# A change to a kernel

A Trainium2 kernel in Tile. Each change is traced through the code before it is run; then its result is given, and at the end why.

## The inputs

From the reference program:

~~~python
D_MODEL = 1024
BATCH = 1
SEQ = 512
DEPTH = 2
HEAD_DIM = 64
ATTN_SCALE = HEAD_DIM ** -0.5
ROPE_THETA = 10000.0
Q_BLOCK = 128
NEG_INF = -1e30
NORM_EPS = 1e-6
A_HEADS = D_MODEL // (4 * HEAD_DIM)
A_KV_HEADS = max(1, A_HEADS // 2)
A_WINDOW = 128
B_HEADS = D_MODEL // (4 * HEAD_DIM)
B_KV_HEADS = 1
CMP_STRIDE = 16
CMP_LEN = 2 * CMP_STRIDE
CMP_HIDDEN = 4 * HEAD_DIM
SLC_LEN = 64
SLC_TOPK = 16
NSA_WINDOW = 512
SLC_FORCED_SCORE = 1e9
C_HEAD_DIM = 128
C_HEADS = D_MODEL // (2 * C_HEAD_DIM)
CONV_WIDTH = 4
GDN_CHUNK = 64
D_FF_RAW = -(-8 * D_MODEL // 3)
D_FF = -(-D_FF_RAW // 256) * 256
A_Q = A_HEADS * HEAD_DIM
A_KV = A_KV_HEADS * HEAD_DIM
B_Q = B_HEADS * HEAD_DIM
B_KV = B_KV_HEADS * HEAD_DIM
B_GATES = 3 * B_HEADS
C_QK = C_HEADS * C_HEAD_DIM
MIX_WIDTH = A_Q + B_Q + C_QK
IN_SPLITS = (A_Q, A_KV, A_KV, B_Q, B_KV, B_KV, B_KV, B_KV, B_KV, B_KV, B_GATES, 3 * C_QK, C_QK, C_HEADS, C_HEADS)
IN_WIDTH = sum(IN_SPLITS)
_drawn_inputs = setup_inputs
def setup_inputs(seed: int = 0) -> dict:
    key = jax.random.key(seed)
    ks = jax.random.split(key, 24)
    f32 = jnp.float32
    L, D = DEPTH, D_MODEL
    cmp_in = CMP_LEN * HEAD_DIM
    def nrm(k, shape, scale):
        return jax.random.normal(k, shape, f32) * scale
    dt = jnp.exp(jax.random.uniform(ks[16], (L, C_HEADS), f32, math.log(1e-3), math.log(1e-1)))
    return {
        'x': nrm(ks[0], (BATCH, SEQ, D), 1.0),
        'c': nrm(ks[1], (BATCH, D), 1.0),
        'norm_mix': 1.0 + nrm(ks[2], (L, D), 0.1),
        'norm_ffn': 1.0 + nrm(ks[3], (L, D), 0.1),
        'ada_w': nrm(ks[4], (L, D, 6 * D), 0.5 * D ** -0.5),
        'ada_b': nrm(ks[5], (L, 6 * D), 0.01),
        'w_in': nrm(ks[6], (L, D, IN_WIDTH), D ** -0.5),
        'attn_sinks': nrm(ks[7], (L, A_HEADS), 1.0),
        'cmp_k_w1': nrm(ks[8], (L, cmp_in, CMP_HIDDEN), cmp_in ** -0.5),
        'cmp_k_w2': nrm(ks[9], (L, CMP_HIDDEN, HEAD_DIM), CMP_HIDDEN ** -0.5),
        'cmp_v_w1': nrm(ks[10], (L, cmp_in, CMP_HIDDEN), cmp_in ** -0.5),
        'cmp_v_w2': nrm(ks[11], (L, CMP_HIDDEN, HEAD_DIM), CMP_HIDDEN ** -0.5),
        'cmp_pe_k': nrm(ks[12], (L, CMP_LEN, HEAD_DIM), 0.1),
        'cmp_pe_v': nrm(ks[13], (L, CMP_LEN, HEAD_DIM), 0.1),
        'gdn_conv_w': nrm(ks[14], (L, CONV_WIDTH, 3 * C_QK), CONV_WIDTH ** -0.5),
        'gdn_A_log': jnp.log(jax.random.uniform(ks[15], (L, C_HEADS), f32, 1.0, 16.0)),
        'gdn_dt_bias': dt + jnp.log(-jnp.expm1(-dt)),
        'gdn_norm': 1.0 + nrm(ks[17], (L, C_HEAD_DIM), 0.1),
        'w_out': nrm(ks[18], (L, MIX_WIDTH, D), MIX_WIDTH ** -0.5),
        'w_gate_up': nrm(ks[19], (L, D, 2 * D_FF), D ** -0.5),
        'w_down': nrm(ks[20], (L, D_FF, D), D_FF ** -0.5),
        'final_norm': 1.0 + nrm(ks[21], (D,), 0.1),
    }
def setup_inputs(seed=0):
    import zlib
    import numpy as np
    out = dict(_drawn_inputs(seed))
    spreads = {}
    factors = {'ada_b': 3.952,
     'attn_sinks': 33.305,
     'cmp_k_w1': 5.295,
     'cmp_k_w2': 5.023,
     'cmp_pe_k': 8.0,
     'cmp_pe_v': 8.0,
     'gdn_A_log': 3.808,
     'gdn_norm': 3.222}
    for name, (base, spread) in spreads.items():
        noise = np.random.default_rng([zlib.crc32(name.encode()), seed]).standard_normal(out[name].shape)
        drawn = base * np.exp(spread * noise) if base else spread * noise
        out[name] = jnp.asarray(drawn.astype(out[name].dtype))
    for name, factor in factors.items():
        out[name] = (out[name] * factor).astype(out[name].dtype)
    return out
~~~

## The kernel

This version passes the check below. Parts that the changes do not touch are left out, as marked.

~~~python
from contextlib import ExitStack
import numpy as np
import concourse.bass as bass
import concourse.tile as tile
from concourse import mybir
F32 = mybir.dt.float32
F32R = mybir.dt.float32r
AF = mybir.ActivationFunctionType
OP = mybir.AluOpType
AX = mybir.AxisListType
PSUM = bass.MemoryType.PSUM
D = 1024
S = 512
DEPTH = 2
NK = 8
NB = 4
NH = 4
HD = 64
CD = 128
D_FF = 2816
NF = D_FF // 128
NCMP = 31
CMPW = 32
EPS = 1e-6
NEG = -1e30
SCALE = HD ** -0.5
AQ, AK, AV, BQ, BKC, BKS, BVS, BKW, BVW, CQKV, CZ, CAB = (
    0, 256, 384, 512, 768, 896, 960, 1024, 1088, 1164, 2700, 3212)
_CONST = {}
def _consts():
# ... lines 31 to 62 left out
    at, cols = {}, 0
    for name, a in parts.items():
        at[name] = (cols, a.shape[1])
        cols += a.shape[1]
    return np.ascontiguousarray(np.concatenate(list(parts.values()), axis=1)), at
CONSTS, CONST_AT = _consts()
def trunk(ctx, tc, I, out, dbg=None):
    nc = tc.nc
    V, A, G, T = nc.vector, nc.scalar, nc.gpsimd, nc.tensor
    dbg = dbg or {}
    cp = ctx.enter_context(tc.tile_pool(name="cp", bufs=1))
    xp = ctx.enter_context(tc.tile_pool(name="xp", bufs=1))
    b8 = ctx.enter_context(tc.tile_pool(name="b8", bufs=8))
    wr = ctx.enter_context(tc.tile_pool(name="wr", bufs=2))
    wp = ctx.enter_context(tc.tile_pool(name="wp", bufs=2))
    c8 = ctx.enter_context(tc.tile_pool(name="c8", bufs=1))
    ab = ctx.enter_context(tc.tile_pool(name="ab", bufs=3))
    s2 = ctx.enter_context(tc.tile_pool(name="s2", bufs=16))
    sm = ctx.enter_context(tc.tile_pool(name="sm", bufs=1))
    ps = ctx.enter_context(tc.tile_pool(name="ps", bufs=3, space=PSUM))
    BANKS = dict(mm=2, gd=2, tp=2, po=2)
    def P(tag, name):
        return ps.tile([128, 512], F32, tag=tag, name=name, bufs=BANKS[tag])
    SLOTS = dict(u=6, acc=1, g=4, vn=1, ot=1, st=1, pt=2)
    SLOT_OF = dict(acc="acc", ssq="st", vn="vn", ot="ot", st="st", ptt="pt", ee="pt")
    for n in ("gsq", "dt", "td", "pq", "p64", "osq", "kd"):
        SLOT_OF[n] = "g"
    def S2(name, dt=F32):
        tag = SLOT_OF.get(name, "u")
        return s2.tile([128, 512], dt, tag=tag, name=name, bufs=SLOTS[tag])
    def B8(tag, name, shape=(128, 4, 512), dt=F32):
        n = int(np.prod(shape[1:]))
        t = b8.tile([128, 2048], dt, tag=tag, name=name, bufs=4 if tag == "h" else 1)
        t = t[:, :n]
        if len(shape) == 3:
            t = t.rearrange("p (a b) -> p a b", a=shape[1])
        return t
    def small(name, n, bufs=2):
        return sm.tile([128, n], F32, tag=name, name=name, bufs=bufs)
    def mm(o, l, r, start=True, stop=True):
        return T.matmul(o, l, r, start=start, stop=stop)
    def view4(t):
        return t.rearrange("p (a b) -> p a b", a=4)
    cst = cp.tile([128, CONST_AT["eye16"][0]], F32, name="cst")
    def const(name):
        a, n = CONST_AT[name]
        return cst[:, a:a + n]
    ident, ones = const("ident"), const("ones")
    nv = 113 + 8
    vrow = [S2(f"vrow{l}") for l in range(DEPTH)]
    vcol = [cp.tile([128, nv], F32, name=f"vcol{l}") for l in range(DEPTH)]
    mods = [cp.tile([128, 48], F32, name=f"mods{l}") for l in range(DEPTH)]
    na = [cp.tile([128, 8], F32, name=f"na{i}") for i in range(2 * DEPTH)]
    hsc = cp.tile([128, DEPTH, 12], F32, name="hsc")
    mhalf = cp.tile([128, 32], F32, name="mhalf")
    onesd = cp.tile([128, 2], F32, name="onesd")
    scol = cp.tile([128, 8], F32, name="scol")
    cst_ = [cp.tile([128, 128], F32, name=f"cs{j}") for j in range(2)]
    xws = [cp.tile([128, 8, 32], F32, name=f"xw{j}") for j in range(2)]
    kc = cp.tile([128, 64], F32, name="kc")
    vcb = cp.tile([128, 2, 128], F32, name="vcb")
    for t in cst_ + xws + [kc, vcb]:
        G.memset(t, 0.0)
    def rows(ap, n):
        return ap.rearrange("(r c) -> r c", c=128)[:n]
    nc.sync.dma_start(cst[:, 0:128], I["consts"][:, 0:128])
    nc.sync.dma_start(vrow[0][113:121, :128], rows(I["c"][0], 8))
    def load_vrows(l):
        v = vrow[l]
        nc.sync.dma_start(v[0:8, :128], rows(I["norm_mix"][l], 8))
        nc.sync.dma_start(v[8:16, :128], rows(I["norm_ffn"][l], 8))
        nc.sync.dma_start(v[16:64, :128], rows(I["ada_b"][l], 48))
        nc.sync.dma_start(v[64:112, :128], I["gdn_conv_w"][l].rearrange("w (r c) -> (w r) c", c=128))
        nc.sync.dma_start(v[112:113, :128], rows(I["gdn_norm"][l], 1))
    load_vrows(0)
    xin = [B8(f"q{2 + j}", f"xin{j}", (128, 2, 1024)) for j in range(2)]
    for j in range(2):
        nc.sync.dma_start(xin[j], I["x"][0, 256 * j:256 * j + 256].rearrange("(b p) c -> p b c", p=128))
    V.memset(mhalf, -0.5)
    V.memset(onesd, 1.0 / D)
    def turn_vrows(l, n):
        p = P("tp", "pv")
        T.transpose(p[:, :n], vrow[l][0:n, :128], ident[0:n, 0:n])
        V.tensor_copy(vcol[l][:, :n], p[:, :n])
    turn_vrows(0, 121)
    A.activation(scol, vcol[0][:, 113:121], AF.Silu)
    def ada_raw():
        return wr.tile([128, 4, 512], F32, tag="wraw", name="araw")
    def ada(l, m, halves=(0, 1), tile_=ada_raw, on_pe=False, eng=G):
        for half in halves:
            c0 = m * D + half * 512
            c = m * 8 + half * 4
            if not on_pe:
                acc = S2("acc")
            for piece in range(2):
                raw = tile_()
                nc.sync.dma_start(raw, I["ada_w"][l, piece * 512:piece * 512 + 512, c0:c0 + 512]
                                  .rearrange("(k p) c -> p k c", p=128))
                for kk in range(4):
                    k = piece * 4 + kk
                    if on_pe:
                        if k == 0:
                            p = P("tp", "pada")
                        for j in range(4):
                            mm(p[:, j:j + 1], raw[:, kk, j * 128:j * 128 + 128], scol[:, k:k + 1],
                               start=(k == 0 and j == 0), stop=(k == 7 and j == 3))
                    elif eng is V:
                        if k == 0:
                            V.tensor_scalar(acc, raw[:, kk], scol[:, 0:1], None, op0=OP.mult)
                        else:
                            V.scalar_tensor_tensor(acc, raw[:, kk], scol[:, k:k + 1], acc, op0=OP.mult, op1=OP.add)
                    else:
                        o = acc if k == 0 else raw[:, kk]
                        A.activation(o, raw[:, kk], AF.Copy, scale=scol[:, k:k + 1])
                        if k:
                            G.tensor_tensor(acc, acc, o, op=OP.add)
                yield
            if on_pe:
                V.tensor_add(mods[l][:, c:c + 4], p[:, 0:4], vcol[l][:, 16 + c:20 + c])
            else:
                p = P("tp", "pada")
                for j in range(4):
                    T.transpose(p[:, j * 128:j * 128 + 128], acc[:, j * 128:j * 128 + 128], ident)
                V.tensor_reduce(mods[l][:, c:c + 4], view4(p), axis=AX.X, op=OP.add)
                V.tensor_add(mods[l][:, c:c + 4], mods[l][:, c:c + 4], vcol[l][:, 16 + c:20 + c])
            if m in (1, 4):
                i = 2 * l + (m == 4)
                g = (0 if m == 1 else 8) + half * 4
                V.scalar_tensor_tensor(na[i][:, half * 4:half * 4 + 4], mods[l][:, c:c + 4], 1.0, vcol[l][:, g:g + 4],
                                       op0=OP.add, op1=OP.mult)
    def run(g):
        for _ in g:
            pass
    HALF = (slice(0, 256), slice(256, 512))
    class Norm:
        def __init__(self):
            self.ssq = S2("ssq")
        def add(self, k, sl=slice(0, 512), eng=V):
            if k == 0:
                A.activation(self.ssq[:, sl], xt[k][:, sl], AF.Square)
                return
            sq = S2("sq")
            A.activation(sq[:, sl], xt[k][:, sl], AF.Square)
            eng.tensor_tensor(self.ssq[:, sl], self.ssq[:, sl], sq[:, sl], op=OP.add)
        def finish(self, na_, b_):
            hh, hl = [], []
            for j in range(2):
                hh.append(B8("h", f"hh{j}", dt=F32R))
                hl.append(B8("h", f"hl{j}", dt=F32R))
            for i, sl in enumerate(HALF):
                p = P("tp", "pstat")
                for b in range(2):
                    mm(p[:, b:b + 1], self.ssq[:, i * 256 + b * 128:i * 256 + b * 128 + 128], onesd[:, 0:1])
                ms = small("ms", 2)
                V.tensor_scalar(ms, p[:, 0:2], EPS, None, op0=OP.add)
                rs = small("rs", 2)
                G.tensor_tensor(rs, ms, mhalf[:, 0:2], op=OP.pow)
                pb = P("po", "pbc")[:, 0:256]
                for b in range(2):
                    mm(pb[:, b * 128:b * 128 + 128], rs[:, b:b + 1].to_broadcast([128, 128]), ident)
                for k in range(NK):
                    t = S2("ht")[:, 0:256]
                    o = hh[k // 4][:, k % 4, sl]
                    bk = b_[:, k:k + 1]
                    V.scalar_tensor_tensor(t, xt[k][:, sl], na_[:, k:k + 1], pb, op0=OP.mult, op1=OP.mult)
                    A.activation(o, t, AF.Identity, bias=bk)
                    V.scalar_tensor_tensor(hl[k // 4][:, k % 4, sl], t, bk, o.bitcast(F32), op0=OP.add, op1=OP.subtract)
            return ([hh[k // 4][:, k % 4] for k in range(NK)], [hl[k // 4][:, k % 4] for k in range(NK)])
    xt = [xp.tile([128, 512], F32, name=f"x{k}") for k in range(NK)]
    for k in range(NK):
        p = P("mm", "px")
        for b in range(NB):
            T.transpose(p[:, b * 128:b * 128 + 128], xin[b // 2][:, b % 2, k * 128:k * 128 + 128], ident)
        A.activation(xt[k], p, AF.Copy)
    first = iter([("h", 0), ("h", 1), ("h", 2), ("h", 3), ("q0", 0), ("q1", 0)])
    def first_raw():
        f = next(first, None)
        return ada_raw() if f is None else B8(f[0], "araw")
    for half in range(2):
        for m in (1, 0):
            run(ada(0, m, (half,), first_raw, m == 0, V))
    norm = Norm()
    for k in range(NK):
        norm.add(k, eng=G)
    def raw_piece(w, r0, nk, c0, n):
        raw = wr.tile([128, 2048], F32, tag="wraw", name="wraw")
        v = raw[:, :nk * n].rearrange("p (k c) -> p k c", k=nk)
        nc.sync.dma_start(v, w[r0:r0 + 128 * nk, c0:c0 + n].rearrange("(k p) c -> p k c", p=128))
        return v
    def split(src, to=None):
        nk, n = src.shape[1], src.shape[2]
        if to is not None:
            hi, lo = to[:, 0], to[:, 1]
        else:
            hi, lo = (wp.tile([128, 1024], F32R, tag=t, name=t)[:, :nk * n].rearrange("p (k c) -> p k c", k=nk)
                      for t in ("whi", "wlo"))
        A.activation(hi, src, AF.Copy)
        V.tensor_tensor(lo, src, hi.bitcast(F32), op=OP.subtract)
        return hi, lo
    def product(p, w, r, c0=0, sl=slice(0, 512)):
        (wh, wl), (rh, rl) = w, r
        n = len(rh)
        for k in range(n):
            a, b = wh[:, k, c0:c0 + 128], wl[:, k, c0:c0 + 128]
            mm(p[:, sl], a, rh[k][:, sl], start=(k == 0), stop=False)
            mm(p[:, sl], a, rl[k][:, sl], start=False, stop=False)
            mm(p[:, sl], b, rh[k][:, sl], start=False, stop=(k == n - 1))
    def update(m, p, g, norm_, sl=slice(0, 512)):
        V.scalar_tensor_tensor(xt[m][:, sl], p[:, sl], g, xt[m][:, sl], op0=OP.mult, op1=OP.add)
        if norm_ is not None:
            norm_.add(m, sl)
    def late():
        nc.sync.dma_start(cst[:, 128:], I["consts"][:, 128:CONST_AT["eye16"][0]])
        for l in range(DEPTH):
            for n, name in enumerate(("attn_sinks", "gdn_A_log", "gdn_dt_bias")):
                src = I[name]
                nc.sync.dma_start(hsc[:, l, 4 * n:4 * n + 4], bass.AP(
                    tensor=src.tensor, offset=src.offset + 4 * l, ap=[[0, 128], [1, 4]]))
        load_vrows(1)
        turn_vrows(1, 113)
    def layer(l, side, norm):
        w_in = I["w_in"][l]
        vc, md = vcol[l], mods[l]
        def feed(n=1):
            for _ in range(n):
                next(side, None)
        h = norm.finish(na[2 * l], md[:, 0:8])
        wt = [[], []]
        tl = [(B8("q0", "wth", (128, 7, 276), F32R), B8("q1", "wtl", (128, 7, 276), F32R)),
              (S2("wth7", F32R)[:, :276].unsqueeze(1), S2("wtl7", F32R)[:, :276].unsqueeze(1))]
        for k0, nk, hl_, o0 in ((0, 4, 0, 0), (4, 3, 0, 4), (7, 1, 1, 0)):
            raw = wr.tile([128, 2048], F32, tag="wraw", name="rawt")[:, :nk * 276].rearrange("p (k c) -> p k c", k=nk)
            for c0, n, o in ((AV, 128, 0), (BVS, 64, 128), (BVW, 76, 192), (CAB, 8, 268)):
                nc.sync.dma_start(raw[:, :, o:o + n], w_in[128 * k0:128 * (k0 + nk), c0:c0 + n]
                                  .rearrange("(k p) c -> p k c", p=128))
            hi, lo = (t[:, o0:o0 + nk] for t in tl[hl_])
            A.activation(hi, raw, AF.Copy)
            V.tensor_tensor(lo, raw, hi.bitcast(F32), op=OP.subtract)
            for k in range(nk):
                wt[0].append(hi[:, k])
                wt[1].append(lo[:, k])
        if l == 0:
            late()
        vtok = c8.tile([128, NB, 256], F32, tag="vtok", name="vtok")
        gt = small("gt", 80, 1).rearrange("p (b c) -> p b c", b=4)
        for b in range(NB):
            p = P("mm", "pvt")[:, 0:276]
            bs = slice(b * 128, b * 128 + 128)
            for k in range(NK):
                mm(p, h[0][k][:, bs], wt[0][k], start=(k == 0), stop=False)
                mm(p, h[0][k][:, bs], wt[1][k], start=False, stop=False)
                mm(p, h[1][k][:, bs], wt[0][k], start=False, stop=(k == NK - 1))
            A.activation(vtok[:, b], p[:, 0:256], AF.Copy)
            V.tensor_copy(gt[:, b], p[:, 256:276])
        sg = small("sg", 80, 1).rearrange("p (b c) -> p b c", b=4)
# ... lines 318 to 323 left out
        V.scalar_tensor_tensor(e, xa, -1.0, xa, op0=OP.mult, op1=OP.max)
        A.activation(e, e, AF.Exp, scale=-1.0)
        z = small("spz", 16, 1)
        V.tensor_scalar(z, e, 2.0, None, op0=OP.add)
# ... lines 328 to 335 left out
        V.scalar_tensor_tensor(q, q, 1.0, z, op0=OP.add, op1=OP.mult)
        V.tensor_scalar(xa, xa, 0.0, None, op0=OP.max)
        V.scalar_tensor_tensor(xa, q, 2.0, xa, op0=OP.mult, op1=OP.add)
# ... lines 339 to 351 left out
        ckv = {n: c8.tile([128, NH, S], F32, tag=n, name=n) for n in ("ck", "cq", "cv", "cz")}
        def conv(p, n, hd):
            ti = {"cq": 0, "ck": 4, "cv": 8}[n] + hd
            cw = [vc[:, 64 + 12 * w + ti:65 + 12 * w + ti] for w in range(4)]
            acc = S2("cacc")
            A.activation(acc, p, AF.Identity, scale=cw[3])
            for s in (1, 2, 3):
                V.scalar_tensor_tensor(acc[:, s:], p[:, :S - s], cw[3 - s], acc[:, s:], op0=OP.mult, op1=OP.add)
            if n != "cv":
                A.activation(ckv[n][:, hd], acc, AF.Silu)
                return
            A.activation(acc, acc, AF.Silu)
            p = P("gd", "pt")
            for c in range(NB):
                T.transpose(p[:, c * 128:c * 128 + 128], acc[:, c * 128:c * 128 + 128], ident)
            V.tensor_tensor(ckv[n][:, :, hd * 128:hd * 128 + 128], view4(p),
                            beta[:, :, hd:hd + 1].to_broadcast([128, 4, 128]), op=OP.mult)
        def pair(c0, then):
            raw = raw_piece(w_in, 0, NK, c0, 256)
            for j in range(2):
                w = split(raw[:, :, j * 128:j * 128 + 128])
                p = P("mm", "pj")
                product(p, w, h)
                then(p, j)
        def convs(n, off):
            for j in range(2):
                pair(CQKV + off + 256 * j, lambda p, i: conv(p, n, 2 * j + i))
                feed()
# ... lines 380 to 383 left out
        def turn(src, c):
            p = P("gd", "pt")
            for hd in range(NH):
                T.transpose(p[:, hd * 128:hd * 128 + 128], src[:, hd, c * 128:c * 128 + 128], ident)
            return p
        def sumsq(p, dst, junk):
            A.activation(junk, p, AF.Square)
            V.tensor_reduce(dst, view4(junk), axis=AX.X, op=OP.add)
        for c in range(NB):
            p = turn(ck, c)
            j = S2("gsq")
            sumsq(p, ss[:, 4 * c:4 * c + 4], j)
            p = turn(cq, c)
            j = S2("gsq")
            sumsq(p, ss[:, 16 + 4 * c:20 + 4 * c], j)
        rr = small("rr", 32, 1)
        V.tensor_scalar(ss, ss, EPS, None, op0=OP.add)
# ... lines 401 to 412 left out
        at = B8("q1", "at", (128, 16, 128))
        qk = B8("q2", "qk", (128, 16, 128))
        for c in range(NB):
            cs = slice(c * 128, c * 128 + 128)
            p = P("tp", "pgr")
            for hd in range(NH):
                i = 4 * c + hd
                mm(p[:, hd * 128:hd * 128 + 128], gg[:, i:i + 1].to_broadcast([128, 128]), const("anc"))
            dt_ = S2("dt")
            V.tensor_tensor(view4(dt_), view4(p), const("mband")[:, 0:128].unsqueeze(1).to_broadcast([128, 4, 128]), op=OP.add)
            for hd in range(NH):
# ... lines 424 to 427 left out
            for hd in range(NH):
                i = 4 * c + hd
                mm(p[:, hd * 128:hd * 128 + 128], bneg[:, i:i + 1].to_broadcast([128, 128]), ident)
            ee = S2("ee")
            V.tensor_tensor(ee, p, dt_, op=OP.mult)
            G.tensor_tensor(view4(dt_), view4(dt_), ident.unsqueeze(1).to_broadcast([128, 4, 128]), op=OP.add)
# ... lines 434 to 451 left out
        for r in range(4):
            s = slice(32 * r, 32 * r + 32)
            V.transpose(al[s], at[s, :, s].rearrange("p m i -> p i m").unsqueeze(2).to_broadcast([32, 32, 2, 16]))
        nc.sync.dma_start(lane[:, 1024:1536], I["consts"][:, CONST_AT["eye16"][0]:])
        for j in range(31):
            n = 31 - j
            G.tensor_tensor(pr[:, :n], al[:, j + 1:, j:j + 1].to_broadcast([128, n, 16]),
                            xl[:, j:j + 1].to_broadcast([128, n, 16]), op=OP.mult)
            G.tensor_tensor(xl[:, j + 1:], xl[:, j + 1:], pr[:, :n], op=OP.add)
        td = S2("td").rearrange("p (a b) -> p a b", a=16)
        for r in range(4):
            s = slice(32 * r, 32 * r + 32)
# ... lines 464 to 467 left out
        for a in range(16):
            for b in (0, 64):
                mm(p16[b + 32:b + 64, a], at[b:b + 32, a, b + 32:b + 64], td[b:b + 32, a])
        pq = S2("pq")
        pq16 = pq.rearrange("p (a b) -> p a b", a=16)
        A.activation(pq[32:64], p[32:64], AF.Copy)
        V.tensor_copy(pq[96:128], p[96:128])
        p = P("gd", "pi2")
        p16 = p.rearrange("p (a b) -> p a b", a=16)
        for a in range(16):
            mm(p16[0:32, a], pq16[32:64, a], up[32:64, a, 32:64])
            mm(p16[32:64, a], up[32:64, a, 32:64], pq16[32:64, a])
            mm(p16[64:96, a], pq16[96:128, a], up[96:128, a, 96:128])
        A.activation(up[0:32, :, 32:64], p16[0:32], AF.Copy)
        A.activation(up[64:96, :, 96:128], p16[64:96], AF.Copy)
        t64 = lane.rearrange("p (a b) -> p a b", a=16)[0:64, :, 0:64]
        V.tensor_copy(t64[0:32, :, 0:32], td[0:32])
# ... lines 485 to 488 left out
        for j in range(2):
            p = P("gd", "pi3").rearrange("p (a b) -> p a b", a=8)
            for a in range(8):
                mm(p[64:128, a], at[0:64, 8 * j + a, 64:128], t64[:, 8 * j + a])
            p64[j] = S2("p64").rearrange("p (a b) -> p a b", a=8)
            A.activation(p64[j][64:128], p[64:128], AF.Copy)
        for j in range(2):
            p = P("gd", "pi4").rearrange("p (a b) -> p a b", a=8)
# ... lines 497 to 501 left out
        for c in range(NB):
# ... lines 503 to 505 left out
            if c < NB - 1:
                p = turn(ck, c)
                kd = S2("kd")
                V.tensor_tensor(view4(kd), view4(p), kdc[:, 4 * c:4 * c + 4].unsqueeze(2).to_broadcast([128, 4, 128]),
                                op=OP.mult)
# ... lines 511 to 519 left out
            for hd in range(NH):
                mm(p[:, hs[hd]], up[:, 4 * c + hd], r_[:, hs[hd]])
            vn = S2("vn")
            A.activation(vn, p, AF.Copy)
            ot = S2("ot")
            if c:
                p = P("gd", "pqs")
                for hd in range(NH):
                    mm(p[:, hs[hd]], cq[:, hd, cs], st[:, hs[hd]])
                for hd in range(NH):
                    i = 4 * c + hd
                    A.activation(ot[:, hs[hd]], p[:, hs[hd]], AF.Identity, scale=qsc[:, i:i + 1])
            if c < NB - 1:
                p = P("gd", "psu")
                for hd in range(NH):
                    mm(p[:, hs[hd]], kd[:, hs[hd]], vn[:, hs[hd]])
                if c == 0:
                    st = S2("st")
                    V.tensor_copy(st, p)
                else:
                    for hd in range(NH):
                        i = 4 * c + hd
# ... lines 542 to 546 left out
            for hd in range(NH):
                i = 4 * c + hd
                if c:
                    V.scalar_tensor_tensor(ot[:, hs[hd]], p[:, hs[hd]], rqs[:, i:i + 1], ot[:, hs[hd]],
                                           op0=OP.mult, op1=OP.add)
                else:
                    A.activation(ot[:, hs[hd]], p[:, hs[hd]], AF.Identity, scale=rqs[:, i:i + 1])
            j = S2("osq")
            so = small("so", 4)
            sumsq(ot, so, j)
# ... lines 557 to 563 left out
            V.scalar_tensor_tensor(view4(j), view4(p), vc[:, 112:113], cz[:, :, cs], op0=OP.mult, op1=OP.mult)
            A.activation(och[:, :, cs], view4(j), AF.Copy)
            V.tensor_tensor(ocl[:, :, cs], view4(j), och[:, :, cs].bitcast(F32), op=OP.subtract)
        def rope(p, dst):
            w = S2("sw")
            for r in range(4):
                A.activation(w[32 * r:32 * r + 32], p[32 * (r ^ 1):32 * (r ^ 1) + 32], AF.Copy)
            V.tensor_tensor(dst, p, const("cos"), op=OP.mult)
            G.tensor_tensor(w, w, const("sin"), op=OP.mult)
            V.tensor_add(dst, dst, w)
        def stack_q(src, half, dst):
            a, b = (slice(0, 64), slice(64, 128)) if half == 0 else (slice(64, 128), slice(0, 64))
            A.activation(dst[a], src[a], AF.Copy)
            V.tensor_tensor(dst[b], src[a], dst[a].bitcast(F32), op=OP.subtract)
        def stack_k(src, half, hi, lo):
            a = slice(64 * half, 64 * half + 64)
            for b in (slice(0, 64), slice(64, 128)):
                A.activation(hi[b], src[a], AF.Copy)
            for b in (slice(0, 64), slice(64, 128)):
                V.tensor_tensor(lo[b], src[a], hi[a].bitcast(F32), op=OP.subtract)
        aq, bq, bqr = (ab.tile([128, 2, 512], F32, tag="ab", name=n) for n in ("aq", "bq", "bqr"))
        kk = [c8.tile([128, 512], F32, tag=n, name=n) for n in ("kcv", "ksw")]
        kk.insert(0, None)
        akd = ab.tile([128, 2, 512], F32, tag="ab4", name="akd", bufs=1)
        def single(view, then):
            w = split(view)
            p = P("mm", "pj")
            product(p, w, h)
            then(p)
        raw = raw_piece(w_in, 0, NK, BKC, 256)
        single(raw[:, :, 0:128], lambda p: A.activation(kk[1], p, AF.Copy))
        raw2 = wr.tile([128, 2048], F32, tag="wraw", name="wraw")[:, :1024].rearrange("p (k c) -> p k c", k=8)
        V.tensor_copy(raw2[:, :, 0:64], raw[:, :, 128:192])
        nc.sync.dma_start(raw2[:, :, 64:128], w_in[:, BKW:BKW + 64].rearrange("(k p) c -> p k c", p=128))
        single(raw2, lambda p: rope(p, kk[2]))
        pe = small("pe", 128, 1)
        nc.sync.dma_start(pe[0:32, 0:64], I["cmp_pe_k"][l])
        nc.sync.dma_start(pe[0:32, 64:128], I["cmp_pe_v"][l])
        p = P("tp", "ppe")
        T.transpose(p[:, 0:32], pe[0:32], ident[0:32, 0:32])
        pet = small("pet", 32, 1)
        V.tensor_copy(pet, p[:, 0:32])
        w2 = c8.tile([128, 2, 3, 64], F32, tag="w2", name="w2")
        for j, n in ((0, "cmp_k_w2"), (1, "cmp_k_w2"), (2, "cmp_v_w2")):
            nc.sync.dma_start(w2[:, :, j], I[n][l].rearrange("(k p) c -> p k c", p=128))
        pc = [P("po", "pcmp") for _ in range(2)]
        kv = kk[1]
        for piece in range(4):
            raw = wr.tile([128, 8, 256], F32, tag="wraw", name="craw")
            for j, n in ((0, "cmp_k_w1"), (1, "cmp_v_w1")):
                nc.sync.dma_start(raw[64 * j:64 * j + 64], I[n][l, 512 * piece:512 * piece + 512]
                                  .rearrange("(a d) c -> d a c", d=64))
            xw = xws[piece % 2]
            win = bass.AP(tensor=kv.tensor, offset=kv.offset + 8 * piece, ap=[kv.ap[0], [1, 8], [16, NCMP]])
            V.tensor_tensor(xw[:, :, 0:NCMP], win,
                            pet[:, 8 * piece:8 * piece + 8].unsqueeze(2).to_broadcast([128, 8, NCMP]), op=OP.add)
            for j in range(2):
                for a in range(8):
                    g = 32 * (a % 4)
                    T.matmul(pc[j][g:g + 32, 0:256], xw[64 * j:64 * j + 64, a], raw[64 * j:64 * j + 64, a],
                             start=(piece == 0 and a < 4), stop=(piece == 3 and a >= 4), tile_position=(64 * j, g))
        hc = S2("hc").rearrange("p (a b) -> p a b", a=2)
        p = P("tp", "pct")
        for j in range(2):
            A.activation(hc[:, j], pc[j][:, 0:256], AF.Copy)
            for i in range(2):
                mm(p[:, 64 * i + 32 * j:64 * i + 32 * j + 32], hc[:, j, 128 * i:128 * i + 128], const("sel"))
# ... lines 631 to 644 left out
        def both(p, j):
            A.activation(bq[:, j], p, AF.Copy)
            rope(p, bqr[:, j])
        def rope_k(p):
            t = S2("kr")
            rope(p, t)
            for j in range(2):
                for b in range(2):
                    A.activation(akd[64 * b:64 * b + 64, j], t[64 * j:64 * j + 64], AF.Copy)
        pair(BQ, both)
        pair(AQ, lambda p, j: rope(p, aq[:, j]))
        single(raw_piece(w_in, 0, NK, AK, 128), rope_k)
        def weights_t(pts, nkb):
            p, t = P("tp", "ppt"), S2("ptt")
            res = []
            for pt in pts:
                o = len(res) * nkb
                for kb in range(nkb):
                    T.transpose(p[:, (o + kb) * 128:(o + kb) * 128 + 128], pt[:, kb * 128:kb * 128 + 128], ident)
                res.append(t[:, o * 128:(o + nkb) * 128])
            n = len(pts) * nkb * 128
            A.activation(t[:, :n], p[:, :n], AF.Copy)
            return res
        def attend(score, order, qb, k0, mask, wgt, sink=None):
            n = (qb + 1 - k0) * 128
# ... lines 670 to 672 left out
            for i, hd in enumerate(order):
                if i % pack == 0:
                    pb, tb = P("mm", "psc"), S2("sc")
                p, t = (x[:, i % pack * n:i % pack * n + n] for x in (pb, tb))
                score(p, hd, slice(qb * 128, qb * 128 + 128), slice(k0 * 128, k0 * 128 + n))
                V.tensor_tensor_reduce(t, p, mask[:, mask.shape[1] - n:], 1.0, -3e38, OP.add, OP.max, mx[:, hd:hd + 1])
                pts[hd] = t
            nm = small("nm", 4, 4)
            if sink is not None:
                V.scalar_tensor_tensor(mx, sink, 1.0 / SCALE, mx, op0=OP.mult, op1=OP.max)
            V.tensor_scalar(nm, mx, -SCALE, None, op0=OP.mult)
            for hd in range(NH):
                A.activation(pts[hd], pts[hd], AF.Exp, bias=nm[:, hd:hd + 1], scale=SCALE,
                             accum_out=lsum[:, hd:hd + 1])
            if sink is not None:
                es = small("es", 4, 4)
                V.tensor_add(es, sink, nm)
                A.activation(es, es, AF.Exp)
                V.tensor_add(lsum, lsum, es)
            V.reciprocal(lsum, lsum)
            if wgt is not None:
                V.tensor_mul(lsum, lsum, wgt)
            for hd in range(NH):
                (V, G)[hd % 2].tensor_scalar(pts[hd], pts[hd], lsum[:, hd:hd + 1], None, op0=OP.mult)
            return pts
        def emit_o(po, j0, qb):
            v = po[:, 0:256].rearrange("p (a b) -> p a b", a=2)
            o = (slice(None), slice(j0, j0 + 2), slice(qb * 128, qb * 128 + 128))
            A.activation(abh[o], v, AF.Copy)
            V.tensor_tensor(abl[o], v, abh[o].bitcast(F32), op=OP.subtract)
        def mix_values(po, pts, nkb, val, start, stop):
            for j2 in range(2):
                two = pts[2 * j2:2 * j2 + 2]
                pt = weights_t(two, nkb) if nkb <= 2 else weights_t(two[:1], nkb) + weights_t(two[1:], nkb)
                for j in range(nkb):
                    for i in range(2):
                        mm(po[64 * i:64 * i + 64, 128 * j2:128 * j2 + 128], val(j, 2 * j2 + i),
                           pt[i][:, j * 128:j * 128 + 128],
                           start=(start and j2 == 0 and j == 0), stop=(stop and j2 == 1 and j == nkb - 1))
        bqs, bks, abh, abl = (B8("h", n, dt=F32R) for n in ("bqs", "bks", "abh", "abl"))
        sink = hsc[:, l, 0:4]
        def score_a(p, hd, qs, ks):
            b = slice(64 * (hd % 2), 64 * (hd % 2) + 64)
            mm(p, aq[b, hd // 2, qs], akd[b, hd // 2, ks])
# ... lines 717 to 725 left out
        for j in range(2):
            stack_k(kk[2], j, bks[:, 2 * j], bks[:, 2 * j + 1])
        cm = const("cmask").rearrange("p (b n) -> p b n", b=NB)
        cvd = const("cvalid").rearrange("p (b n) -> p b n", b=NB)
        for qb in range(NB):
# ... lines 731 to 742 left out
            for hd in range(NH):
                A.activation(t4[:, hd], t4[:, hd], AF.Exp, bias=nm[:, hd:hd + 1], scale=SCALE)
            V.tensor_tensor(t4, t4, cvd[:, qb].unsqueeze(1).to_broadcast([128, 4, NCMP]), op=OP.mult)
            V.tensor_reduce(lsum, t4, axis=AX.X, op=OP.add)
# ... lines 747 to 755 left out
                def score_b(p, hd, qs, ks):
                    mm(p, bqs[:, hd, qs], bks[:, 2 * br, ks], stop=False)
                    mm(p, bqs[:, hd, qs], bks[:, 2 * br + 1, ks], start=False)
                pts = attend(score_b, (0, 1, 2, 3), qb, 0, const("mfull"), sg[:, qb, 4 + 4 * br:8 + 4 * br])
                mix_values(po, pts, qb + 1, lambda j, hd: vtok[:, j, 128 + 64 * br:192 + 64 * br], False, br == 1)
            emit_o(po, 2, qb)
            feed()
        oh = [abh[:, j] for j in range(4)] + [och[:, j] for j in range(4)]
        ol = [abl[:, j] for j in range(4)] + [ocl[:, j] for j in range(4)]
        norm = Norm()
        for piece in range(4):
            raw = raw_piece(I["w_out"][l], 0, NK, 256 * piece, 256)
            if piece == 3:
                w = [split(raw[:, :, j * 128:j * 128 + 128]) for j in range(2)]
                for sl in HALF:
                    for j in range(2):
                        p = P(("mm", "gd")[j], "pw")
                        product(p, w[j], (oh, ol), 0, sl)
                        update(6 + j, p, md[:, 22 + j:23 + j], norm, sl)
                break
            for j in range(2):
                m = 2 * piece + j
                p = P(("mm", "gd")[j], "pw")
                product(p, split(raw[:, :, j * 128:j * 128 + 128]), (oh, ol))
                update(m, p, md[:, 16 + m:17 + m], norm)
        return norm
    def ffn(l, side, norm):
        md = mods[l]
        h = norm.finish(na[2 * l + 1], md[:, 24:32])
        wg, wd = I["w_gate_up"][l], I["w_down"][l]
        for g in range(6):
            f0, nt = max(4 * g - 2, 0), 4 if g else 2
            hh, hl = (B8(f"q{g % 2 * 2 + j}", n, dt=F32R) for j, n in ((0, "fh"), (1, "fl")))
            for t0 in range(0, nt, 2):
                rg = raw_piece(wg, 0, NK, (f0 + t0) * 128, 256)
                ru = raw_piece(wg, 0, NK, D_FF + (f0 + t0) * 128, 256)
                for j in range(2):
                    t = t0 + j
                    wgs, wus = split(rg[:, :, j * 128:j * 128 + 128]), split(ru[:, :, j * 128:j * 128 + 128])
                    for sl in HALF if f0 + t == 0 else (slice(0, 512),):
                        pg, pu = P("mm", "pg"), P("gd", "pu")
                        product(pg, wgs, h, 0, sl)
                        product(pu, wus, h, 0, sl)
                        s = S2("sil")[:, sl]
                        A.activation(s, pg[:, sl], AF.Silu)
                        V.tensor_tensor(s, s, pu[:, sl], op=OP.mult)
                        A.activation(hh[:, t, sl], s, AF.Copy)
                        V.tensor_tensor(hl[:, t, sl], s, hh[:, t, sl].bitcast(F32), op=OP.subtract)
                next(side, None)
            r = ([hh[:, t] for t in range(nt)], [hl[:, t] for t in range(nt)])
            if f0 + nt < NF:
                for c0 in range(0, D, 512):
                    raw = raw_piece(wd, f0 * 128, nt, c0, 512)
                    for c1 in range(0, 512, 256):
                        w = split(raw[:, :, c1:c1 + 256])
                        for c2 in (0, 128):
                            m = (c0 + c1 + c2) // 128
                            p = P("tp" if c2 else "po", "pd")
                            product(p, w, r, c2)
                            update(m, p, md[:, 40 + m:41 + m], None)
                    next(side, None)
                continue
            norm = Norm()
            w = []
            for c0 in range(0, D, 512):
                raw = raw_piece(wd, f0 * 128, nt, c0, 512)
                for c1 in range(0, 512, 256):
                    t = c8.tile([128, 2, 4, 256], F32R, tag=("ck", "cq", "cv", "cz")[len(w)], name="wres")
                    w.append(split(raw[:, :, c1:c1 + 256], t))
            for sl in HALF:
                for m in range(NK):
                    p = P(("po", "tp", "mm", "gd")[m % 4], "pd")
                    product(p, w[m // 2], r, m % 2 * 128, sl)
                    update(m, p, md[:, 40 + m:41 + m], norm, sl)
        return norm
    def chain(*gens):
        for g in gens:
            yield from g
    for l in range(DEPTH):
        side = chain(*[ada(l, m) for m in ((2, 4, 3, 5) if l == 0 else (5,))])
        norm = layer(l, side, norm)
        run(side)
        side = chain(*[ada(1, m) for m in (1, 0, 2, 3, 4)]) if l == 0 else iter(())
        norm = ffn(l, side, norm)
        run(side)
    fn = ab.tile([128, 1024], F32, tag="ab", name="fn")
    src = I["final_norm"]
    nc.sync.dma_start(fn, bass.AP(tensor=src.tensor, offset=src.offset, ap=[[0, 128], [1, 1024]]))
    for b in range(NB):
        p2 = [P("mm", "pf"), P("gd", "pf")]
        for k in range(NK):
            T.transpose(p2[k // 4][:, 128 * (k % 4):128 * (k % 4) + 128], xt[k][:, b * 128:b * 128 + 128], ident)
        s = small("fs", 2)
        j = S2("fsq")
        for n in range(2):
            A.activation(j, p2[n], AF.Square, accum_out=s[:, n:n + 1])
        r = small("fr", 1)
        V.tensor_add(r, s[:, 0:1], s[:, 1:2])
        V.tensor_scalar(r, r, 1.0 / D, EPS, op0=OP.mult, op1=OP.add)
        G.tensor_tensor(r, r, mhalf[:, 0:1], op=OP.pow)
        o = ab.tile([128, 1024], F32, tag="ab", name="of")
        for n in range(2):
            V.scalar_tensor_tensor(o[:, 512 * n:512 * n + 512], p2[n], r[:, 0:1], fn[:, 512 * n:512 * n + 512],
                                   op0=OP.mult, op1=OP.mult)
        nc.sync.dma_start(out[0, b * 128:b * 128 + 128], o)
_INS = ["x", "c", "norm_mix", "norm_ffn", "ada_w", "ada_b", "w_in", "attn_sinks", "cmp_k_w1", "cmp_k_w2", "cmp_v_w1",
        "cmp_v_w2", "cmp_pe_k", "cmp_pe_v", "gdn_conv_w", "gdn_A_log", "gdn_dt_bias", "gdn_norm", "w_out",
        "w_gate_up", "w_down", "final_norm"]
def kernel(**inputs):
    import concourse.bacc as bacc
    from concourse.bass_utils import run_bass_kernel_spmd
    nc = bacc.Bacc("TRN2", target_bir_lowering=False, num_devices=1, dynamic_dma_scratch_size=1024)
    arrays, aps = {}, {}
    for name in _INS:
        a = np.ascontiguousarray(inputs[name])
        arrays[f"in_{name}_dram"] = a
        aps[name] = nc.dram_tensor(f"in_{name}_dram", a.shape, mybir.dt.from_np(a.dtype), kind="ExternalInput").ap()
    arrays["consts_dram"] = CONSTS
    aps["consts"] = nc.dram_tensor("consts_dram", CONSTS.shape, F32, kind="ExternalInput").ap()
    out = nc.dram_tensor("out_0_dram", (1, S, D), F32, kind="ExternalOutput").ap()
    with tile.TileContext(nc, schedule_with_timeline_sim=True) as tc, ExitStack() as ctx:
        trunk(ctx, tc, aps, out)
    r = run_bass_kernel_spmd(nc, [arrays], core_ids=[0])
    return r.results[0]["out_0_dram"]
~~~

## The check

Each version is built for the chip and then run in the instruction-level simulator with its race detector on. The run must end, and the outputs must be finite and agree with the reference within bounds. A version can fail by a data race, a semaphore race, a deadlock, NaN or inf, wrong values, a read of memory that it has not written, or a refusal by the build. The simulator fills memory that was never written with NaN and refuses most reads of bytes that still belong to an earlier tile. Tile gives a tile its slot at its first write; tiles of one tag take their slots in the order in which the code first writes them, while other ready work may be reordered; a deadlock over slots is found when the kernel is built.

## Change 1, to the kernel above

~~~diff
--- before.py
+++ after.py
@@ -148,18 +148,20 @@
     A.activation(scol, vcol[0][:, 113:121], AF.Silu)
     def ada_raw():
         return wr.tile([128, 4, 512], F32, tag="wraw", name="araw")
+    def ada_raw2():
+        return ab.tile([128, 2, 512], F32, tag="ab", name="araw2")
     def ada(l, m, halves=(0, 1), tile_=ada_raw, on_pe=False, eng=G):
         for half in halves:
             c0 = m * D + half * 512
             c = m * 8 + half * 4
-            if not on_pe:
-                acc = S2("acc")
-            for piece in range(2):
+            k = 0
+            acc = None
+            while k < NK:
                 raw = tile_()
-                nc.sync.dma_start(raw, I["ada_w"][l, piece * 512:piece * 512 + 512, c0:c0 + 512]
+                nk = raw.shape[1]
+                nc.sync.dma_start(raw, I["ada_w"][l, k * 128:(k + nk) * 128, c0:c0 + 512]
                                   .rearrange("(k p) c -> p k c", p=128))
-                for kk in range(4):
-                    k = piece * 4 + kk
+                for kk in range(nk):
                     if on_pe:
                         if k == 0:
                             p = P("tp", "pada")
@@ -167,15 +169,17 @@
                             mm(p[:, j:j + 1], raw[:, kk, j * 128:j * 128 + 128], scol[:, k:k + 1],
                                start=(k == 0 and j == 0), stop=(k == 7 and j == 3))
                     elif eng is V:
-                        if k == 0:
-                            V.tensor_scalar(acc, raw[:, kk], scol[:, 0:1], None, op0=OP.mult)
+                        if acc is None:
+                            V.tensor_scalar(raw[:, kk], raw[:, kk], scol[:, 0:1], None, op0=OP.mult)
                         else:
-                            V.scalar_tensor_tensor(acc, raw[:, kk], scol[:, k:k + 1], acc, op0=OP.mult, op1=OP.add)
+                            V.scalar_tensor_tensor(raw[:, kk], raw[:, kk], scol[:, k:k + 1], acc, op0=OP.mult, op1=OP.add)
+                        acc = raw[:, kk]
                     else:
-                        o = acc if k == 0 else raw[:, kk]
-                        A.activation(o, raw[:, kk], AF.Copy, scale=scol[:, k:k + 1])
-                        if k:
-                            G.tensor_tensor(acc, acc, o, op=OP.add)
+                        A.activation(raw[:, kk], raw[:, kk], AF.Copy, scale=scol[:, k:k + 1])
+                        if acc is not None:
+                            G.tensor_tensor(raw[:, kk], raw[:, kk], acc, op=OP.add)
+                        acc = raw[:, kk]
+                    k += 1
                 yield
             if on_pe:
                 V.tensor_add(mods[l][:, c:c + 4], p[:, 0:4], vcol[l][:, 16 + c:20 + c])
@@ -801,7 +805,7 @@
                         V.tensor_tensor(s, s, pu[:, sl], op=OP.mult)
                         A.activation(hh[:, t, sl], s, AF.Copy)
                         V.tensor_tensor(hl[:, t, sl], s, hh[:, t, sl].bitcast(F32), op=OP.subtract)
-                next(side, None)
+                    next(side, None)
             r = ([hh[:, t] for t in range(nt)], [hl[:, t] for t in range(nt)])
             if f0 + nt < NF:
                 for c0 in range(0, D, 512):
@@ -835,7 +839,7 @@
         side = chain(*[ada(l, m) for m in ((2, 4, 3, 5) if l == 0 else (5,))])
         norm = layer(l, side, norm)
         run(side)
-        side = chain(*[ada(1, m) for m in (1, 0, 2, 3, 4)]) if l == 0 else iter(())
+        side = chain(*[ada(1, m, tile_=ada_raw2) for m in (1, 0, 2, 3, 4)]) if l == 0 else iter(())
         norm = ffn(l, side, norm)
         run(side)
     fn = ab.tile([128, 1024], F32, tag="ab", name="fn")
~~~

### Trace

1. The diff, hunk by hunk.
 - `ada_raw2()` is new: a [128, 2, 512] F32 tile, pool `ab`, tag "ab" (bufs=3).
 - `ada`: `acc = S2("acc")` goes. `piece`/`kk` become a `while k < NK` loop with `nk = raw.shape[1]`, and the DMA takes rows `k*128:(k+nk)*128`.
 - `ada`, `eng is V`: the running sum is written in place into `raw[:, kk]`, reading the previous slice `acc`.
 - `ada`, else branch: A scales `raw[:, kk]` in place, G adds `acc` into it, then `acc = raw[:, kk]`.
 - `ffn`: `next(side, None)` moves from the `t0` loop into the `j` loop.
 - Driver: the side chain for layer 0's `ffn` uses `tile_=ada_raw2`.

2. Are the row ranges right? With `nk`=4: k=0 loads rows 0:512 and k runs to 4; then rows 512:1024, k to 8, stop. With `nk`=2: rows 0:256, 256:512, 512:768, 768:1024. `scol[:, k:k + 1]` uses the running k, so slice kk of the second 4-slice tile meets column 4+kk. On the PE path `start` fires at k=0, j=0 and `stop` at k=7, j=3, as before. The indexing closes.

3. Is the sum right? V: slice 0 becomes raw0*s0; slice 1 becomes raw1*s1 + slice 0; slice 4, in the next tile, reads slice 3 of the former. After k=7, `acc` is the last slice, shape [128, 512], and the four transposes read it. Else branch: A scales slice k, G adds `acc`; all SBUF operands, legal for GpSimd. Elementwise input and output are the same bytes at the same addresses, and Tile orders A to G by the tile's accesses. Every byte was written by the DMA first. The values close.

4. Does the prologue hold? The four runs take 8 tiles from `first_raw`: h, h, h, h, q0, q1, then two "wraw". The V runs (m=1) use tiles 1,2 and 5,6; each run goes to its end at once through `run`, so the transposes that release the last slice are traced before anything else. Tag "h" has 4 slots, q0 and q1 one each, and no tile of the prologue waits for a later one. The last two, in "wraw", serve `on_pe`, which keeps nothing across pieces except the PSUM bank. Closed.

5. Layer 0's `ffn` with "ab": each piece needs the previous tile only until its first add, so at most two of three slots are live in the chain; aq, bq, bqr belong to finished work. Ten halves of 4 pieces give 40 yields. The `ffn` calls `next` 2*(1+2*5)=22 times in the `j` loops and 5*2=10 times after down pieces, 32 in all; `run(side)` issues the rest before layer 1's norm reads `mods[1]`. Here `rg` and `ru` own "wraw" alone. Closed.

6. The new lifetime in `layer` at l=0. The side chain there is `ada(l, m)` for m in (2, 4, 3, 5), with the default `ada_raw`: tag "wraw", pool `wr`, bufs=2. Before the change, a raw tile's last read was issued before `yield`, since the sum lived in tag "acc". Now `acc = raw[:, kk]` is a slice of the wraw tile and outlives `yield`. After an odd call, the tile of piece 0 is held until piece 1's first add. After an even call, piece 1's tile is held too, because the transposes come only on the next call. So from the first `feed()` until the chain ends, one of the two wraw slots is always held by a tile whose last reader is traced at the following `feed()`.

7. Does one remaining slot suffice in the conv phase? `pair` writes one raw tile, splits it, and releases it; the next raw or araw takes that slot. After the first feed, X0 holds slot 0; the next pair's raw uses slot 1; at the second feed X1 takes slot 1 once that raw is split, its first add releases X0, and X1 then holds slot 1 while slot 0 is free. This runs.

8. Is there a place that needs two wraw tiles at once with the chain suspended? Yes: `raw = raw_piece(w_in, 0, NK, BKC, 256)`, then `raw2 = wr.tile(... tag="wraw" ...)` and `V.tensor_copy(raw2[:, :, 0:64], raw[:, :, 128:192])`. `raw` is live until that copy has read it, and the copy is raw2's first write, so it needs its own slot. With the held araw tile that is three tiles for two slots.

9. Is the chain suspended there? It has 4*2*2 = 16 yields, and a 17th call ends it. `convs` calls `feed()` twice per call; it is defined for cq, ck and cv, so about 6 calls before this place. The calls of `convs` and some other lines of `layer` are left out, so the exact count is not printed; to empty the chain would take 17 calls by here, while four more `feed()` calls stand afterwards in the qb loop and `run(side)` follows the layer. A chain still running is what the printed lines indicate. Layer 1's chain has only 4 yields and probably ends in the convs.

10. Could the holder be released early by reordering? If piece 0 is held, its reader needs the next araw tile, which is traced after raw2 in the same tag and so is first written after it. If piece 1 is held, the reader is the transposes into `P("tp", "pada")`. From raw2 through the `pct` tile all lines are printed and none feeds, so that "tp" tile comes after `pct`. `pct` needs `hc`, hence `pc`, hence the four craw tiles, which are wraw tiles written after raw2. Either way the release waits on raw2, and raw2 waits on the release. The cycle does not depend on timing.

11. Ranking: no race or uninitialised read shows up; Tile orders the in-place updates, and arithmetic and shapes agree. The slot cycle at `raw2` in layer 0 is met when the kernel is built, before any value exists. The forecast is a deadlock over the two "wraw" slots; the remaining doubt is the number of feeds in the left-out lines.

Verdict before the run: it deadlocks (chance of passing: 6 in 100).

### Result

The version deadlocked.

~~~text
DeadlockException: Deadlock detected!
Tile w2_8058 (needed by I-8059, InstDMACopy from kernel.py::612) is waiting for a slot of tag 'w2' (without tag= or offset=, a tile's tag is its name) of pool 'c8' (bufs=1); all of that tag's slots are held by w2_2039.
Tile wraw_1992 (needed by I-1994, InstDMACopy from kernel.py::601) is waiting for a slot of tag 'wraw' (without tag= or offset=, a tile's tag is its name) of pool 'wr' (bufs=2); all of that tag's slots are held by araw_1498, wraw_1960.
If the tiles on a line above must be live at the same time, raise bufs= for their tag or give some of them another tag.
  line 880, in kernel: with tile.TileContext(nc, schedule_with_timeline_sim=True) as tc, ExitStack() as ctx:
~~~

## Trying a fix

Step 8, with step 10's cycle: `wraw_1992` is `raw2`, whose DMA at line 601 finds `araw_1498`, the suspended sum, and `wraw_1960`, the BKC `raw`, in both slots. The sum must leave `raw` before each `yield`; `w2_8058` is only the later layer queued behind `w2_2039`.

~~~diff
--- before.py
+++ after.py
@@ -177,7 +177,8 @@
                     else:
                         A.activation(raw[:, kk], raw[:, kk], AF.Copy, scale=scol[:, k:k + 1])
+                        o = S2("acc") if kk == nk - 1 else raw[:, kk]
                         if acc is not None:
-                            G.tensor_tensor(raw[:, kk], raw[:, kk], acc, op=OP.add)
-                        acc = raw[:, kk]
+                            G.tensor_tensor(o, raw[:, kk], acc, op=OP.add)
+                        acc = o
                     k += 1
                 yield
~~~

The last add of each piece writes tag "acc", so no `raw` tile has a reader after `yield`. One "acc" slot suffices: the next piece's first add, or the transposes, read the old sum before the next one is written. The tag again takes its 2 KiB per partition, which the passing kernel also held. `nk` is 4 or 2, so the last slice always has a sum to add. A second fault among the `araw2` tiles, never reached by a run, is the remaining risk, and a small one. Chance of passing: 90 in 100.

The patched version passed the check.

The run confirms that moving each piece's last sum to tag "acc" removes the deadlock, and it shows no second fault; it was not a run on a chip. The patch cures the fault and gives up part of the change: one add in each piece is no longer in place. The forecast's "no `raw` tile has a reader after `yield`" is false for `eng is V`, where `acc = raw[:, kk]` stays; `run` drives that path without a pause. "The sum must leave `raw` before each `yield`" is stricter than the message, which also offers a larger `bufs=` or another tag; neither was tried here.

## Why change 1 failed

The check's text gives the order in which a tag's slots are taken, the written order, and the message names the two tiles that hold them; a held tile frees its slot only after its last use. Before the change, `acc = S2("acc")` kept the running sum out of tag "wraw", so a suspended chain held none of that tag's slots.

On a chip. The build stops while the instructions are being ordered, so no program exists and nothing reaches a chip.

The trace in hindsight. Step 8 decided it, with step 10 showing that the release waits on raw2. The failing run settles step 9's doubt, which rested on left-out lines: an araw tile was still held there, so the chain was suspended. Its 16 yields recount correctly, as do the 40 yields of step 5; its 6 feeds stay an estimate, because the calls of `convs` are left out.

Step 8 calls the copy "raw2's first write", which holds in the order of the code; the message shows that the DMA into the other half, which does not wait for the copy, was the one asking for the slot. The cycle is the same, because `raw` is still released only after the copy into raw2.

Step 5 is false in "Here `rg` and `ru` own "wraw" alone": `raw_piece(wd, ...)` in `ffn` takes that tag too, which does not alter the finding. Step 5's case for `ada_raw2` met no objection in the run of the patched version, where no sum outlives `yield` in an `ab` tile.

To carry over. When a running sum is moved into a streamed tile inside a generator, check whether the tile now outlives a `yield`, and count the tiles of its tag that the interleaved code must hold at once before the generator resumes.
